# A change to a kernel

A Trainium2 kernel in raw Bass. Each change is traced through the code before it is run; then its result is given, and at the end why.

## The inputs

From the reference program:

~~~python
D_MODEL = 2048
BATCH = 1
SEQ = 512
DEPTH = 1
DEC_BATCH = 8
DEC_SEQ = 8
PAST_LEN = 4096
PAGE_SIZE = 128
HEAD_DIM = 128
N_Q_HEADS = 8
N_KV_HEADS = 2
ATTN_W = N_Q_HEADS * HEAD_DIM
KV_W = N_KV_HEADS * HEAD_DIM
LRU_W = D_MODEL // 2
N_LRU_BLOCKS = 8
LRU_BLOCK = LRU_W // N_LRU_BLOCKS
CONV_W = 4
LRU_C = 8.0
MIX_W = ATTN_W + LRU_W
IN_W = ATTN_W + 2 * KV_W + 2 * LRU_W
D_FF = 4 * D_MODEL
WINDOW = 128
ATTN_BLOCK = WINDOW
N_BUCKETS = 32
MAX_DISTANCE = 128
N_META = 16
EPS = 1e-6
kernel_name = "hymba_griffin_swa_sink_hybrid_step"
_drawn_inputs = setup_inputs
def setup_inputs(seed: int = 0) -> dict:
    key = jax.random.key(seed)
    ks = jax.random.split(key, 32)
    f32 = jnp.float32
    def nrm(k, shape, scale):
        return jax.random.normal(k, shape, f32) * scale
    kv_buf = min(WINDOW, PAST_LEN)
    u = jax.random.uniform(ks[15], (DEPTH, LRU_W), f32, 0.9, 0.999)
    a0 = u ** (1.0 / LRU_C)
    lru_lambda = jnp.log(a0) - jnp.log1p(-a0)
    return {
        "x_prompt": nrm(ks[0], (BATCH, SEQ, D_MODEL), 1.0),
        "x_sample": nrm(ks[1], (DEC_BATCH, DEC_SEQ, D_MODEL), 1.0),
        "cache_k_win": nrm(ks[2], (DEPTH, DEC_BATCH, kv_buf, N_KV_HEADS, HEAD_DIM), 1.0),
        "cache_v_win": nrm(ks[3], (DEPTH, DEC_BATCH, kv_buf, N_KV_HEADS, HEAD_DIM), 1.0),
        "state_conv": nrm(ks[4], (DEPTH, DEC_BATCH, CONV_W - 1, LRU_W), 1.0),
        "state_lru": nrm(ks[5], (DEPTH, DEC_BATCH, LRU_W), 0.5),
        "meta_tokens": nrm(ks[6], (N_META, D_MODEL), 1.0),
        "norm_mix_g": 1.0 + nrm(ks[7], (DEPTH, D_MODEL), 0.02),
        "w_in": nrm(ks[8], (DEPTH, D_MODEL, IN_W), D_MODEL ** -0.5),
        "conv_w": nrm(ks[9], (DEPTH, CONV_W, LRU_W), CONV_W ** -0.5),
        "conv_b": nrm(ks[10], (DEPTH, LRU_W), 0.01),
        "w_gate_a": nrm(ks[11], (DEPTH, N_LRU_BLOCKS, LRU_BLOCK, LRU_BLOCK), LRU_BLOCK ** -0.5),
        "b_gate_a": nrm(ks[12], (DEPTH, LRU_W), 0.01),
        "w_gate_x": nrm(ks[13], (DEPTH, N_LRU_BLOCKS, LRU_BLOCK, LRU_BLOCK), LRU_BLOCK ** -0.5),
        "b_gate_x": nrm(ks[14], (DEPTH, LRU_W), 0.01),
        "lru_lambda": lru_lambda,
        "attn_sinks": nrm(ks[16], (DEPTH, N_Q_HEADS), 1.0),
        "rel_bias": nrm(ks[17], (N_BUCKETS, N_Q_HEADS), 0.5),
        "attn_out_g": 1.0 + nrm(ks[18], (DEPTH, ATTN_W), 0.02),
        "rec_out_g": 1.0 + nrm(ks[19], (DEPTH, LRU_W), 0.02),
        "w_out": nrm(ks[20], (DEPTH, MIX_W, D_MODEL), MIX_W ** -0.5),
        "norm_mlp_g": 1.0 + nrm(ks[21], (DEPTH, D_MODEL), 0.02),
        "w_up": nrm(ks[22], (DEPTH, D_MODEL, D_FF), D_MODEL ** -0.5),
        "w_down": nrm(ks[23], (DEPTH, D_FF, D_MODEL), D_FF ** -0.5),
        "final_norm_g": 1.0 + nrm(ks[24], (D_MODEL,), 0.02),
    }
def setup_inputs(seed=0):
    import zlib
    import numpy as np
    out = dict(_drawn_inputs(seed))
    spreads = {}
    factors = {'b_gate_a': 24.069,
     'b_gate_x': 8.0,
     'attn_sinks': 8.0,
     'attn_out_g': 72.186,
     'rec_out_g': 68.452,
     'norm_mlp_g': 13.315,
     'final_norm_g': 22.616}
    for name, (base, spread) in spreads.items():
        noise = np.random.default_rng([zlib.crc32(name.encode()), seed]).standard_normal(out[name].shape)
        drawn = base * np.exp(spread * noise) if base else spread * noise
        out[name] = __import__('jax').numpy.asarray(drawn.astype(out[name].dtype))
    for name, factor in factors.items():
        out[name] = (out[name] * factor).astype(out[name].dtype)
    return out
~~~

## The kernel

This version passes the check below. Parts that the changes do not touch are left out, as marked.

~~~python
from contextlib import ExitStack
import numpy as np
import concourse.bass as bass
from concourse import mybir
F32 = mybir.dt.float32
F32R = mybir.dt.float32r
ALU = mybir.AluOpType
ACT = mybir.ActivationFunctionType
AX = mybir.AxisListType
P = 128
D_MODEL = 2048
SEQ = 512
META = 16
# ... lines 14 to 16 left out
KV = 2
GQ = HEADS // KV
WINDOW = 128
LRU_W = 1024
NB = LRU_W // P
# ... lines 22 to 26 left out
TP = META + SEQ
TS = DEC_B * DEC_T
T = TP + TS
HALF = T // 2
TA = T - META
HA = TA // 2
KT = D_MODEL // P
BANK = 512
SEQ_S = HIST + DEC_T
CONV_IN = HIST + TP + DEC_B * SEQ_S
LT = CONV_IN - HIST
LH = LT // 2
S0 = TP + HIST
SLAB_K = 8
SLAB = SLAB_K * P
RING = 4
# ... lines 43 to 45 left out
SLABS_IN = SLABS_REC + SLABS_QKV
SLABS_OUT = KT * 2
# ... lines 48 to 54 stand in the diff
MASKED = -1e30
GY = 384
# ... lines 57 to 59 left out
_COLS = [("g_mix", KT), ("conv_w", CONV_W * NB), ("conv_b", NB), ("b_a", NB), ("b_x", NB), ("lam", NB),
         ("g_att", HEADS), ("g_rec", NB), ("g_mlp", KT), ("g_fin", KT), ("sink_p", HEADS), ("sink_s", KV),
# ... lines 62 to 71 left out
UP = D_FF // (2 * P)
DEPTH = KT // 2
DOWN = UP + DEPTH - 1
TILES2 = UP + DOWN
QSLOTS = DEPTH + 1
HW = HA
CW = 4 * HW
def window(v):
    if v < UP:
        return list(range(DEPTH))
    t = v - UP
    return list(range(max(0, t - DEPTH + 1), min(t + 1, UP)))
# ... lines 84 to 89 stand in the diff
    return j if v < UP else DEPTH + j
SUMMED = range(1, DEPTH + 1)
# ... lines 92 to 94 left out
X_OPERAND = [0, 1, 2, 5, 4, 3, 6]
# ... lines 96 to 126 left out
        self.eng, self.sem, self.base, self.k = eng, sem, 0, 0
# ... lines 128 to 135 left out
def hymba_layer(nc, weights, x_t, params, consts, rel_bias, onehot, gy_mask, w_gates, cache_kt, cache_v,
# ... lines 137 to 149 left out
    def sb(name, shape, dt, offset):
        return nc.alloc_sbuf_tensor_at(name, [P] + shape, dt, offset=offset)
# ... lines 152 to 154 left out
    CB = CW * 4
    quads_at = region(QSLOTS * QUAD)
    stage_at = region(4 * CB)
# ... lines 158 to 179 left out
    quad = sb("quad", [QSLOTS, 2, 7, HW], F32R, quads_at)
    stage = sb("stage", [2, 4, HW], F32, stage_at)
# ... lines 182 to 187 stand in the diff
    w_pair = sb("w_pair", [3, 2, SLAB_K, P], F32R, pairs_at)
    ramp = sb("ramp", [3, 4, HW], F32, quads_at + 6 * QUAD)
    fin = sb("fin", [3, 4, HW], F32, quads_at + 3 * QUAD)
    fin_b = sb("fin_b", [3, 4, HW], F32, quads_at + 4 * QUAD)
    fin_sq = sb("fin_sq", [4, HW], F32, stage_at + 2 * CB)
    fin_acc = sb("fin_acc", [4, HW], F32, stage_at + 3 * CB)
# ... lines 194 to 197 left out
    def home(v):
        b = HOME[v]
        if b < 2:
            return stage[:, b, :, :]
        if b < 5:
            return ramp[:, b - 2, :, :]
        return fin[:, b - 5, :, :] if b < 8 else fin_b[:, b - 8, :, :]
# ... lines 205 to 212 left out
    acc = small("acc", [T])
    sq = small("sq", [2, T])
# ... lines 215 to 220 left out
    rn_rec, rn_att = mlp_a, mlp_b
# ... lines 222 to 249 left out
    half_out = sb("half_out", [T], F32, stage_at)
# ... lines 251 to 254 left out
    ps = ctx.enter_context(nc.psum_tensor("ps", [P, 8, BANK], F32))
    def sem(name):
        return ctx.enter_context(nc.semaphore(name))
# ... lines 258 to 269 left out
    slab_used = sem("slab_used")
    group_out = sem("group_out")
# ... lines 272 to 279 left out
    diag_ready = sem("diag_ready")
    spread_ready = sem("spread_ready")
    sp_atanh = sem("sp_atanh")
    rb_ready = sem("rb_ready")
# ... lines 284 to 301 left out
    rec_squared = sem("rec_squared")
    rec_added = sem("rec_added")
    rec_scaled = sem("rec_scaled")
# ... lines 305 to 316 left out
    h_half = sem("h_half")
    h_ready = sem("h_ready")
    h_squared = sem("h_squared")
    h_added = sem("h_added")
    e21_ready = sem("e21_ready")
    h_stored = sem("h_stored")
    blk_landed = [sem(f"blk_landed{i}") for i in range(6)]
    wh_ready = sem("wh_ready")
    wl_ready = sem("wl_ready")
# ... lines 326 to 330 left out
    seeded = sem("seeded")
    relu_ready = sem("relu_ready")
# ... lines 333 to 339 stand in the diff
    quad_lo = sem("quad_lo")
    diff_ready = sem("diff_ready")
# ... lines 342 to 345 left out
    diff_lo = sem("diff_lo")
# ... lines 347 to 357 left out
    def col(name, i=0, n=1):
        a = COL[name][0]
        return par[:, a + i:a + i + n]
    def dcol(name, i):
        return par[:, bass.ds(i + COL[name][0], 1)]
    def acc_pair(b, width=HA):
        return ps[:, 2 * b:2 * b + 2, 0:width]
    def live(buf, k=None):
        return halves(buf[:, META:T] if k is None else buf[:, k, META:T])
    def live_at(flat, k):
        return flat[:, bass.ds(k * T + META, TA)]
    def sample(buf, at):
        return buf[:, at:at + DEC_B * SEQ_S].rearrange("p (b t) -> p b t", b=DEC_B)
    rec_f = rec[:, :, :].rearrange("p k t -> p (k t)")
# ... lines 372 to 376 left out
    def halves(ap):
        return ap.rearrange("p (h n) -> p h n", h=2)
    def h_tile(m):
        return h_f[:, bass.ds(m * TA, TA)] if not isinstance(m, int) else h_res[:, m, :]
    def w_block(v, b):
        return blk[:, (4 * v + b) % 6, 0:len(window(v)) * P]
    def w_operand(v, i):
        flat = w_t2[:, 0:len(window(v)) * P] if i == 3 else w_block(v, [0, 3, 3, None, 0, 1, 2][i])
        return flat.rearrange("p (k n) -> p k n", n=P)
    def w_half(v, i, lo):
        return w_pair[:, (7 * v + i) % 3, lo, 0:len(window(v)), :]
    def quad_src(n):
        return quad_in[:, (n % 2 if n < DEPTH else 1), :, :]
    def quad_slot(n):
        return UP_SLOT[n] if n < DEPTH else (n - 1) % QSLOTS
# ... lines 392 to 398 stand in the diff
        if UP <= v < 2 * UP - 1:
            return DEPTH + v - UP + 1
# ... lines 401 to 409 left out
    def _(sp):
        def raw_load(i, slot, wait):
# ... lines 412 to 461 left out
        def base_load(v):
            t = v - UP
            if t < DEPTH:
                sp.wait_ge(h_stored, 48 * DEPTH)
# ... lines 466 to 468 left out
                sp.wait_ge(home_stored[HOME[v]], 16 * stores_before(v))
            sp.dma_start(home_flat(v), h_dram[t % DEPTH]).then_inc(base_landed[HOME[v]], 16)
# ... lines 471 to 476 stand in the diff
            if j not in SUMMED:
                sp.dma_start(quad_src(n).rearrange("p b n -> p (b n)"), hid_dram[j]).then_inc(hid_landed, 16)
                return
            sp.dma_start(quad_src(n)[:, 0:3, :].rearrange("p b n -> p (b n)"), hid_dram[j, :, 0:3 * HW]).then_inc(hid_landed, 16)
            if j != 2:
                sp.wait_ge(diff_lo, n if j in (1, 8) else n - 1)
# ... lines 483 to 537 left out
        sp.wait_ge(h_stored, 48 * DEPTH)
# ... lines 539 to 542 left out
    def _(pe):
        def products(slot, k, buf, kk, first, last, meta=False):
            c0, width = (0, HALF) if meta else (META, HA)
            wh, wl = w_hi[slot][:, k, :], w_lo[slot][:, k, :]
            for part, (w, lo) in enumerate(((wh, 0), (wh, 1), (wl, 0))):
                for half in range(2):
                    ins = nc.tensor.matmul(ps[:, 2 * buf + half, 0:width], w,
# ... lines 550 to 562 stand in the diff
            slab(s, slot, buf, 0, True, False, meta=meta)
            slab(s + 1, slot + 1, buf, 8, False, True, meta=meta)
        def token_sums(*parts, cols=NORM_ALL, bank=7):
            for t, c in enumerate(norm_blocks(cols)[0]):
                for j, part in enumerate(parts):
                    ins = nc.tensor.matmul(ps[:, bank, BANK - 8 + t:BANK - 7 + t], part[:, c:c + P], ones[:, 0:1],
                                           start=j == 0, stop=j == len(parts) - 1)
            ins.then_inc(sums_ready, 1)
        def spread(n, width=TA, bank=5):
            pe.wait_ge(diag_ready, n + 1)
            for i, c in enumerate(range(0, width, BANK)):
                w = min(BANK, width - c)
                ins = nc.tensor.matmul(ps[:, bank + i, 0:w], ones, diag[:, c:c + w], start=True, stop=True)
            ins.then_inc(spread_ready, 1)
        def spread_half(src, bank):
            nc.tensor.matmul(ps[:, bank, 0:HW], ones, src, start=True, stop=True).then_inc(spread_ready, 1)
# ... lines 579 to 581 left out
        def gates(n):
            pe.wait_ge(conv_ready, n + 1)
            pe.wait_ge(gate_landed, (n + 1) * 16)
            for gi in range(2):
                for half in range(2):
                    ins = nc.tensor.matmul(ps[:, 4 + 2 * gi + half, 0:LH], gate_w[:, gi, :],
# ... lines 588 to 609 left out
        slab(4, 0, 0, 0, True, False, meta=True)
# ... lines 611 to 613 left out
        slab(5, 1, 0, 8, False, True, meta=True)
# ... lines 615 to 727 left out
        slab(S_OUT, 0, 0, 8, True, True, rec_ready_k)
        pe.wait_ge(o_added, NU)
        token_sums(acc)
        pe.wait_ge(o_copied, NU)
# ... lines 732 to 750 stand in the diff
                pe.wait_ge(s1_ready, v)
            elif i == 2:
                pe.wait_ge(p4_ready, v)
            else:
                at = {1: 1, 3: 2, 4: 4, 5: 5, 6: 7}[i]
                pe.wait_ge(evac, EV[v - 1] + at)
        def product(v, i, quads, opens, closes):
            wh, wl = w_half(v, i, 0), w_half(v, i, 1)
            sow = not (v >= UP and i in SEEDED)
            for j in quads:
                k, slot = j - window(v)[0], quad_at(v, j)
                for step, (w, lo) in enumerate(((wh, 0), (wh, 1), (wl, 0))):
                    ins = nc.tensor.matmul(ps[:, i, 0:HW], w[:, k, :], quad[:, slot, lo, X_OPERAND[i], :],
                                           start=sow and opens and j == quads[0] and step == 0,
                                           stop=closes and j == quads[-1] and step == 2, skip_group_check=not sow)
# ... lines 766 to 796 stand in the diff
                return
            quads = window(v)
            newest = quad_number(v, quads[-1])
            for i in range(7):
                bank_free(v, i)
                pe.wait_ge(wl_ready, 7 * v + i + 1)
                if i == 0:
                    pe.wait_ge(quad_lo, newest + 1)
# ... lines 805 to 810 stand in the diff
            for t, c in enumerate(norm_blocks(NORM_HALF[0])[0]):
                at = BANK - 8 + 3 * (1 - half) + t
                ins = nc.tensor.matmul(ps[:, 7, at:at + 1], src[:, c:c + P], ones[:, 0:1], start=opens and t == 0, stop=True,
                                       skip_group_check=True)
            return ins
# ... lines 816 to 831 left out
    def _(act):
        def w_high(s, slot, free=True):
# ... lines 834 to 838 left out
        def root(n, blocks=5, at=nrm):
            act.wait_ge(var_ready, n + 1)
            nc.scalar.activation(at[:, 0, 0:blocks], at[:, 1, 0:blocks], ACT.Sqrt).then_inc(root_ready, 1)
# ... lines 842 to 1026 left out
        def square_h(m, slot):
            act.wait_ge(h_ready, m + 1)
            if isinstance(m, int) and m < 2:
                nc.scalar.activation(sq[:, m, META:T], h_tile(m), ACT.Square).then_inc(h_squared, 1)
            else:
                act.wait_ge(h_added, m - 1)
                nc.scalar.activation(sq[:, slot, META:T], h_tile(m), ACT.Square).then_inc(h_squared, 1)
        def store_h(j):
            act.wait_ge(e21_ready, j + 1)
            at = h_dram[j] if isinstance(j, int) else h_dram[bass.ds(j, 1)].rearrange("o p c -> (o p) c")
            act.dma_start(at[:, 0:HW], h_f[:, bass.ds(j * 2 * TA, HW)]).then_inc(h_stored, 16)
            act.dma_start(at[:, HW:3 * HW], h_f[:, bass.ds(j * 2 * TA + TA, TA)]).then_inc(h_stored, 16)
            act.dma_start(at[:, 3 * HW:CW], part[:, 3, :]).then_inc(h_stored, 16)
        def gain_h(n):
            if n >= 2:
                act.wait_ge(quad_lo, n - 1)
                act.wait_ge(diff_ready, 3 * (n - 1))
            nc.scalar.activation(quad_src(n)[:, 0:4:3, :], halves(h_tile(2 * n)), ACT.Copy,
# ... lines 1045 to 1078 stand in the diff
                    act.wait_ge(rb_ready, 5)
                else:
                    act.wait_ge(prod_done, 7 * (UP if n <= 2 * DEPTH else UP + n - DEPTH - 1))
            if EARLY <= n < DEPTH:
                nc.scalar.activation(quad[:, quad_slot(n), 0, 0, :], h_tile(2 * n)[:, 0:HW], ACT.Copy,
                                     scale=col("g_mlp", 2 * n))
                nc.scalar.activation(quad[:, quad_slot(n), 0, 1:3, :], halves(h_tile(2 * n + 1)), ACT.Copy,
                                     scale=col("g_mlp", 2 * n + 1)).then_inc(quad_hi, 1)
                return
            nc.scalar.activation(quad[:, quad_slot(n), 0, 0:3, :], quad_src(n)[:, 0:3, :], ACT.Copy).then_inc(quad_hi, 1)
        def diff_high(n):
            if n - DEPTH in SUMMED:
                act.wait_ge(s_landed[n % 2], 16 * ((n - DEPTH + 1) // 2))
            else:
                act.wait_ge(diff_ready, diffs_before(n + 1))
            nc.scalar.activation(quad[:, quad_slot(n), 0, 3:7, :], diff_buf(n), ACT.Copy).then_inc(diff_hi, 1)
        def w_round(v, i):
            if v >= TILES2:
                return
            o = 7 * v + i
            if o >= 3:
                act.wait_ge(prod_done, o - 2)
            else:
                act.wait_ge(slab_used, SLABS - 3 + [0, 1, 3][i])
            if i in (0, 1, 6):
                blk_wait(act, v, {0: 0, 1: 3, 6: 2}[i])
            else:
                act.wait_ge(w_summed, 4 * v + {4: 1, 3: 2, 2: 3, 5: 4}[i])
            nc.scalar.activation(w_half(v, i, 0), w_operand(v, i), ACT.Copy).then_inc(wh_ready, 1)
        def seed(v, i):
# ... lines 1109 to 1112 left out
                act.wait_ge(p4_ready, v)
            else:
# ... lines 1115 to 1120 stand in the diff
            act.wait_ge(prod_done, 7 * v + 1)
# ... lines 1122 to 1144 stand in the diff
                fin_square(v - 2 * UP)
            w_round(v + 1, 0)
            if more:
                seed(v + 1, 1)
                seed(v + 1, 2)
            w_round(v + 1, 1)
            if more:
                seed(v + 1, 5)
                seed(v + 1, 6)
            w_round(v + 1, 2)
# ... lines 1155 to 1165 left out
        with act.Fori(1, KT // 2 - TURN // 2) as j:
            for b in range(2):
                w_high(j * 4 + S_OUT + 4 + 2 * b, 2 * b)
                w_high(j * 4 + S_OUT + 5 + 2 * b, 2 * b + 1)
                square_h(j * 2 + b, b)
            store_h(j)
        gain_h(1)
        gain_h(2)
        for i in range(SLABS_OUT - TURN, SLABS_OUT):
            w_high(S_OUT + i, i % RING)
        quad_high(1)
# ... lines 1177 to 1207 stand in the diff
            if f == 0:
                act.wait_ge(diff_lo, DEPTH + UP)
                nc.scalar.activation(fin_acc[:, :, :], home(v), ACT.Square).then_inc(fin_squared, 1)
            else:
                if f > 1:
                    act.wait_ge(fin_added, f - 1)
                nc.scalar.activation(fin_sq[:, :, :], home(v), ACT.Square).then_inc(fin_squared, 1)
# ... lines 1215 to 1236 left out
    def _(pool):
        step = Steps(pool, pool_step)
        def w_low(s, slot, free=True):
# ... lines 1240 to 1274 left out
        def add_rec(n, first):
            pool.wait_ge(rec_squared, n + 1)
            if first:
                pool.wait_ge(sums_ready, 1)
                nc.gpsimd.tensor_copy(acc[:, META:T], sq[:, 0, META:T]).then_inc(rec_added, 1)
            else:
                pool.wait_ge(rec_added, n)
                nc.gpsimd.tensor_tensor(acc[:, META:T], acc[:, META:T], sq[:, 0, META:T], ALU.add).then_inc(rec_added, 1)
# ... lines 1283 to 1332 left out
        def add_h(m, slot):
            pool.wait_ge(h_squared, m + 1)
            if isinstance(m, int) and m == 0:
                pool.wait_ge(sums_ready, 3)
                nc.gpsimd.tensor_copy(acc[:, META:T], sq[:, 0, META:T]).then_inc(h_added, 1)
            else:
                pool.wait_ge(h_added, m)
                nc.gpsimd.tensor_tensor(acc[:, META:T], acc[:, META:T], sq[:, slot, META:T], ALU.add).then_inc(h_added, 1)
        for b in range(3):
            w_low(S_OUT + 4 + b, b)
        add_h(0, 0)
        w_low(S_OUT + 7, 3)
        add_h(1, 1)
        with pool.Fori(1, KT // 2 - TURN // 2) as j:
            for b in range(2):
                w_low(j * 4 + S_OUT + 4 + 2 * b, 2 * b)
                w_low(j * 4 + S_OUT + 5 + 2 * b, 2 * b + 1)
# ... lines 1350 to 1357 stand in the diff
            r = fin_rb[:, half:half + 1, :].to_broadcast([P, 2, HW])
            for f in range(3):
                y = home(2 * UP - 1 + f)[:, 2 * half:2 * half + 2, :]
                nc.gpsimd.tensor_tensor(y, y, r, ALU.mult).then_inc(y_pool_ready, 1)
    @block.vector
    def _(dve):
        step = Steps(dve, dve_step)
        v = nc.vector
        def diagonals(n, features, cols=NORM_ALL, bank=7, at=nrm, dst=diag):
# ... lines 1367 to 1369 left out
            root, var, r, a = (at[:, i, 0:nb] for i in range(4))
# ... lines 1371 to 1385 left out
        def spread_out(n, dst, cols=NORM_ALL, bank=5):
# ... lines 1387 to 1393 left out
        def rsqrt(n, features, dst, cols=NORM_ALL):
# ... lines 1395 to 1490 left out
        dve.wait_ge(slab_used, 3)
        with dve.Fori(0, NB) as n:
            rec_block(n)
        step.base, step.k = first_base + NB * STEPS_REC, 0
        with dve.Fori(0, KV) as j:
            for b in range(2):
# ... lines 1497 to 1507 stand in the diff
        v.tensor_tensor(live(q, 1), acc_pair(1), live(rb), ALU.mult).then_inc(group_out, 1)
        with dve.Fori(1, HEADS // 2 - 1) as j:
# ... lines 1510 to 1515 stand in the diff
            kind, i, g = UNITS[u]
            return (keys_of(i)[1], slice(0, GQ)) if kind == "prompt" else (P + TS, slice(0, 1))
        def front(u):
# ... lines 1519 to 1522 left out
            if u == 2:
                dve.wait_ge(slab_used, SLABS_IN)
# ... lines 1525 to 1527 left out
            if kind == "prompt":
# ... lines 1529 to 1531 left out
                dst = probs[u % 3][:, :, 0:nk]
            else:
                s_in, bias, sink = ps[:, b0, 0:nk], bias_s[:, i, g, :], col("sink_s", g)
                dst = probs[u % 3][:, 0, 0:nk]
# ... lines 1536 to 1556 left out
        for u in range(NU + 1):
            if u == 2:
                dve.wait_ge(slab_used, SLABS_IN)
                v.tensor_tensor(live(q, HEADS - 1), acc_pair(1), live(rb), ALU.mult).then_inc(group_out, 1)
# ... lines 1561 to 1563 left out
                norm(u - 1)
        for k in range(HEADS):
# ... lines 1566 to 1576 stand in the diff
            dve.wait_ge(h_ready, j * 2 + 2)
            v.tensor_tensor(part[:, 3, :], h_f[:, bass.ds(j * 2 * TA + HW, HW)], h_f[:, bass.ds(j * 2 * TA + TA + HW, HW)],
                            ALU.add).then_inc(e21_ready, 1)
        def quad_wait(n):
            if n < DEPTH:
                dve.wait_ge(u_ready, 2 * n + 2)
# ... lines 1583 to 1598 stand in the diff
            dve.wait_ge(diff_ready, diffs_before(n) + 2)
# ... lines 1600 to 1607 stand in the diff
            v.tensor_tensor(quad[:, quad_slot(n), 1, 3:7, :], diff_buf(n),
                            quad[:, quad_slot(n), 0, 3:7, :].bitcast(F32), ALU.subtract).then_inc(diff_lo, 1)
        def w_rest(u, i):
            if u >= TILES2:
                return
            dve.wait_ge(wh_ready, 7 * u + i + 1)
            v.tensor_tensor(w_half(u, i, 1), w_operand(u, i), w_half(u, i, 0).bitcast(F32), ALU.subtract).then_inc(wl_ready, 1)
        def w_sum(u, k):
            if u >= TILES2:
                return
            dst, a, b, waits = [(w_block(u, 0), w_block(u, 0), w_block(u, 1), 1),
# ... lines 1619 to 1644 left out
        def relu(u):
            dve.wait_ge(evac, EV[u + 1])
            c = home(u)
            for h in range(2):
                ch, r = c[:, 2 * h:2 * h + 2, :], rb[:, META + h * HW:META + (h + 1) * HW]
                ins = v.scalar_tensor_tensor(ch, ch, 0.0, r.rearrange("p (o n) -> p o n", o=1).to_broadcast([P, 2, HW]),
                                             ALU.max, ALU.mult)
            ins.then_inc(relu_ready, 1)
        def rb_half(h):
            dve.wait_ge(spread_ready, 4 + h)
            v.tensor_copy(rb[:, META + h * HW:META + (h + 1) * HW], ps[:, 7, 0:HW]).then_inc(rb_ready, 1)
        def unit(u):
# ... lines 1657 to 1664 stand in the diff
            dve.wait_ge(prod_done, 7 * u + 2)
            dve.wait_ge(s1_ready, u + 1)
            if u - 2 in SUMMED:
                dve.wait_ge(s_summed, 3 * (u - 2))
# ... lines 1669 to 1687 stand in the diff
            dve.wait_ge(p4_ready, u + 1)
            v.tensor_tensor(c[:, 3, :], part[:, 1, :], bank[4], ALU.subtract).then_inc(evac, 1)
            if u - 1 in SUMMED:
                hid_sums(u - 1)
            w_rest(u + 1, 0)
            w_sum(u + 1, 0)
            if u == TILES2 - 1:
                fin_add(6)
                fin_fold()
            dve.wait_ge(prod_done, 7 * u + 6)
            dve.wait_ge(evac, EV[u] + 3)
            v.tensor_tensor(c[:, 2, :], part[:, 3, :], bank[5], ALU.subtract).then_inc(evac, 1)
            w_sum(u + 1, 1)
            w_rest(u + 1, 1)
            if EVACS[u] == 7:
# ... lines 1703 to 1709 stand in the diff
            w_rest(u + 1, 2)
            w_sum(u + 1, 3)
            if 2 * UP < u < 2 * UP + 6:
                fin_add(u - 2 * UP)
        def fin_add(f):
# ... lines 1715 to 1717 left out
            v.tensor_tensor(fin_acc[:, :, :], fin_acc[:, :, :], fin_sq[:, :, :], ALU.add).then_inc(fin_added, 1)
        def fin_fold():
            dve.wait_ge(fin_added, 6)
# ... lines 1721 to 1742 stand in the diff
        diff_low(0)
        with dve.Fori(1, KT // 2 - TURN // 2) as j:
# ... lines 1745 to 1747 left out
        quad_diff(1)
        first = SLABS_OUT - 2 * TURN
# ... lines 1750 to 1791 stand in the diff
        root, var, r, a = (nrm_b[:, i, 0:6] for i in range(4))
        dve.wait_ge(sums_ready, 5)
        v.tensor_scalar(var, ps[:, 7, BANK - 8:BANK - 2], 1.0 / D_MODEL, EPS, ALU.mult, ALU.add).then_inc(var_ready, 1)
        dve.wait_ge(var_ready, 5)
        dve.wait_ge(root_ready, 5)
        step(v.reciprocal(r, root))
# ... lines 1798 to 1929 left out
~~~

## The check

Each version is built for the chip and then run in the instruction-level simulator with its race detector on. The run must end, and the outputs must be finite and agree with the reference within bounds. A version can fail by a data race, a semaphore race, a deadlock, NaN or inf, wrong values, a read of memory that it has not written, or a refusal by the build. The simulator fills memory that was never written with NaN and refuses most reads of bytes that still belong to an earlier tile.

## Change 1, to the kernel above

~~~diff
--- before.py
+++ after.py
@@ -48,7 +48,6 @@
 S_OUT = SLABS_IN
 SLABS = SLABS_IN + SLABS_OUT
 G_OUT = 2 * NB + HEADS + 2 * KV
-G_MLP = G_OUT + 2 * KT
 NORM_X, NORM_ALL = (0, T), (META, TA)
 NORM_HALF = [(0, HA), (HA, HA)]
 SCALE = 128 ** -0.5
@@ -84,6 +83,7 @@
 UP_SLOT = [8, 0, 1, 5, 2, 3, 4, 6]
 EARLY = 4
 TURN = 4
+HEAD = 4
 def quad_at(v, j):
     return UP_SLOT[j] if v < UP else (DEPTH - 1 + j) % QSLOTS
 def quad_number(v, j):
@@ -182,6 +182,7 @@
     quad_in = sb("quad_in", [2, 4, HW], F32, stage_at + CB)
     diff = sb("diff", [4, HW], F32, stage_at + 3 * CB)
     diff_b = sb("diff_b", [4, HW], F32, quads_at + 5 * QUAD)
+    late = sb("late", [2, 6, HW], F32, stage_at + CB)
     part = sb("part", [4, HW], F32, sums_at)
     blk = sb("blk", [6, SLAB], F32, blocks_at)
     w_t2 = sb("w_t2", [SLAB], F32, t2_at)
@@ -333,7 +334,7 @@
     hid_squared = sem("hid_squared")
     home_stored = [sem(f"home_stored{i}") for i in range(2 + 3)]
     base_landed = [sem(f"base_landed{i}") for i in range(HOMES)]
-    a21_ready = sem("a21_ready")
+    rec_head = sem("rec_head")
     u_ready = sem("u_ready")
     hid_landed = sem("hid_landed")
     quad_hi = sem("quad_hi")
@@ -392,7 +393,7 @@
     def diff_buf(n):
         if n - DEPTH in (2, 4, 6):
             return diff_b[:, :, :]
-        return quad_in[:, 0, :, :] if EARLY < n < DEPTH and n % 2 else diff[:, :, :]
+        return late[:, n % 2, 0:4, :] if EARLY <= n < DEPTH else diff[:, :, :]
     def quad_formed(v):
         if v == UP - 12:
             return DEPTH
@@ -471,6 +472,8 @@
         def hid_load(j):
             n = DEPTH + j
             sp.wait_ge(quad_lo, n)
+            if j == 0:
+                sp.wait_ge(diff_lo, DEPTH)
             if j - 1 not in SUMMED:
                 sp.wait_ge(diff_ready, diffs_before(n))
             sp.wait_ge(home_stored[HOME[j]], 16 * (stores_before(j) + 1))
@@ -550,13 +553,15 @@
                                            act_tile(lo, kk)[:, c0 + half * width:c0 + (half + 1) * width],
                                            start=first and part == 0, stop=last and part == 2)
             return ins
-        def slab(s, slot, buf, k0, first, last, ready=None, meta=False):
+        def slab(s, slot, buf, k0, first, last, ready=None, meta=False, head=None):
             pe.wait_ge(hi_ready, s + 1)
             pe.wait_ge(lo_ready, s + 1)
             for k in range(SLAB_K):
                 if ready is not None:
                     ready(k)
                 ins = products(slot, k, buf, k0 + k, first and k == 0, last and k == SLAB_K - 1, meta)
+                if k == head:
+                    ins.then_inc(rec_head, 1)
             ins.then_inc(slab_used, 1)
         def group(g, s, slot, buf, meta=False):
             pe.wait_ge(group_out, g - 1)
@@ -732,19 +737,30 @@
         slab(S_OUT + 1, 1, 1, 8, True, True)
         spread(2)
         for b in range(2):
-            pe.wait_ge(group_out, G_OUT + b + 1)
+            pe.wait_ge(h_half, b + 1)
             slab(S_OUT + 2 + b, 2 + b, b, 0, True, True, att_ready_k if b == 0 else None)
+        pe.wait_ge(group_out, G_OUT + 1)
         with pe.Fori(1, KT // 2 - TURN // 2) as j:
             for b in range(4):
-                pe.wait_ge(group_out, j * 4 + G_OUT + b - 1)
+                if b % 2:
+                    pe.wait_ge(group_out, j * 2 + (G_OUT + b // 2))
+                else:
+                    pe.wait_ge(h_half, j * 2 + b // 2)
                 slab(j * 4 + S_OUT + b, b, b % 2, 8 - 8 * (b % 2), True, True)
         for i in range(SLABS_OUT - 2 * TURN, SLABS_OUT):
-            pe.wait_ge(group_out, G_OUT + i - 1)
-            slab(S_OUT + i, i % RING, i % 2, 0 if i < SLABS_OUT - TURN else 8, True, True)
+            m = i - (SLABS_OUT - 2 * TURN) + KT - TURN
+            if m == KT - TURN:
+                pe.wait_ge(h_half, m)
+            elif m < KT + 2:
+                pe.wait_ge(group_out, G_OUT + m - 1)
+            else:
+                pe.wait_ge(h_ready, m - 5)
+            slab(S_OUT + i, i % RING, i % 2, 0 if i < SLABS_OUT - TURN else 8, True, True,
+                 head=HEAD if i == SLABS_OUT - 1 else None)
         def bank_free(v, i):
             if v == 0:
                 if i < 4:
-                    pe.wait_ge(group_out, G_MLP - 1 + i // 2)
+                    pe.wait_ge(h_ready, KT - 1 + i // 2)
             elif v >= UP and i in SEEDED:
                 pe.wait_ge(seeded, 4 * (v - UP) + SEEDED.index(i) + 1)
             elif i == 0:
@@ -766,31 +782,30 @@
             if closes:
                 ins.then_inc(prod_done, 1)
         def first_unit():
-            for i in range(3):
-                bank_free(0, i)
-                pe.wait_ge(wl_ready, i + 1)
-                if i == 0:
-                    pe.wait_ge(quad_lo, EARLY)
-                product(0, i, list(range(EARLY)), True, False)
-            for j in range(EARLY, DEPTH):
-                pe.wait_ge(quad_lo, j + 1)
-                for i in range(3):
-                    product(0, i, [j], False, j == DEPTH - 1)
-                if j == DEPTH - 2:
-                    pe.wait_ge(h_added, KT)
-                    token_sums(acc)
-            for i in range(3, 7):
-                bank_free(0, i)
-                pe.wait_ge(wl_ready, i + 1)
-                if i == 3:
-                    pe.wait_ge(diff_lo, DEPTH)
-                product(0, i, window(0), True, True)
-                if i == 4:
-                    pe.wait_ge(diag_ready, 4)
-                    spread_half(acc[:, 0:HW], 7)
-                if i == 5:
-                    pe.wait_ge(rb_ready, 4)
-                    spread_half(acc[:, HW:TA], 7)
+            early, late_q = list(range(EARLY)), list(range(EARLY, DEPTH))
+            for i0, landed in ((0, quad_lo), (3, diff_lo)):
+                trio = range(i0, i0 + 3)
+                for i in trio:
+                    bank_free(0, i)
+                    pe.wait_ge(wl_ready, i + 1)
+                    if i == i0:
+                        pe.wait_ge(landed, EARLY)
+                    product(0, i, early, True, False)
+                for j in late_q[:-2]:
+                    pe.wait_ge(landed, j + 1)
+                    for i in trio:
+                        product(0, i, [j], False, False)
+                pe.wait_ge(landed, DEPTH - 1)
+                product(0, i0, late_q[-2:-1], False, False)
+                pe.wait_ge(landed, DEPTH)
+                product(0, i0, late_q[-1:], False, True)
+                for i in trio[1:]:
+                    product(0, i, late_q[-2:], False, True)
+            pe.wait_ge(h_added, KT)
+            token_sums(acc)
+            bank_free(0, 6)
+            pe.wait_ge(wl_ready, 7)
+            product(0, 6, window(0), True, True)
         def unit(v):
             if v == 0:
                 first_unit()
@@ -805,6 +820,12 @@
                 if i == 3:
                     pe.wait_ge(diff_lo, newest + 1)
                 product(v, i, quads, True, True)
+                if v == 1 and i == 0:
+                    pe.wait_ge(diag_ready, 4)
+                    spread_half(acc[:, 0:HW], 7)
+                if v == 1 and i == 1:
+                    pe.wait_ge(rb_ready, 4)
+                    spread_half(acc[:, HW:TA], 7)
         for v in range(TILES2):
             unit(v)
         def column_sums(src, half, opens=False):
@@ -1045,34 +1066,37 @@
                                  scale=col("g_mlp", 2 * n)).then_inc(u_ready, 1)
             nc.scalar.activation(quad_src(n)[:, 1:3, :], halves(h_tile(2 * n + 1)), ACT.Copy,
                                  scale=col("g_mlp", 2 * n + 1)).then_inc(u_ready, 1)
-        def gain_a21(n):
-            if n == DEPTH - 1:
-                act.wait_ge(diff_ready, 3 * EARLY + 1)
-            nc.scalar.activation(part[:, (n - EARLY) % 3, :], h_tile(2 * n)[:, HW:TA], ACT.Copy, scale=col("g_mlp", 2 * n))\
-                .then_inc(a21_ready, 1)
-        def gain_psum(n):
-            act.wait_ge(quad_lo, n)
-            act.wait_ge(diff_ready, 3 * n)
-            nc.scalar.activation(ps[:, 4, 0:HW], h_tile(2 * n)[:, 0:HW], ACT.Copy, scale=col("g_mlp", 2 * n))\
-                .then_inc(u_ready, 1)
-            nc.scalar.activation(ps[:, 5:7, 0:HW], halves(h_tile(2 * n + 1)), ACT.Copy, scale=col("g_mlp", 2 * n + 1))\
-                .then_inc(u_ready, 1)
+        def gain_late(n):
+            if n == 4:
+                act.wait_ge(quad_lo, 4)
+                act.wait_ge(diff_ready, 3 * 4)
+            elif n == 6:
+                act.wait_ge(h_half, KT)
+            else:
+                act.wait_ge(diff_lo, n - 1)
+            act.wait_ge(h_ready, 2 * n + 2)
+            dst = (home(0)[:, 0:4:3, :], home(0)[:, 1:3, :]) if n == 6 else (late[:, n % 2, 2:6:3, :], late[:, n % 2, 3:5, :])
+            nc.scalar.activation(dst[0], halves(h_tile(2 * n)), ACT.Copy, scale=col("g_mlp", 2 * n)).then_inc(u_ready, 1)
+            nc.scalar.activation(dst[1], halves(h_tile(2 * n + 1)), ACT.Copy, scale=col("g_mlp", 2 * n + 1)).then_inc(u_ready, 1)
         def quad_high(n):
             if n < EARLY:
                 act.wait_ge(u_ready, 2 * n + 2)
                 if n in (1, 2):
                     act.wait_ge(slab_used, SLABS - TURN)
                 if n == 3:
-                    act.wait_ge(h_stored, 48 * 4)
+                    act.wait_ge(h_stored, 48 * 6)
                     act.wait_ge(e21_ready, 4)
             elif n < DEPTH:
-                act.wait_ge(slab_used, SLABS)
                 if n == 4:
-                    act.wait_ge(group_out, G_MLP)
+                    act.wait_ge(rec_head, 1)
+                    act.wait_ge(group_out, G_OUT + KT)
+                else:
+                    act.wait_ge(slab_used, SLABS)
                 if n == DEPTH - 1:
-                    act.wait_ge(h_stored, 48 * DEPTH)
-                    act.wait_ge(u_ready, 2 * n + 2)
-                    act.wait_ge(diff_ready, 3 * n)
+                    act.wait_ge(h_stored, 48 * (DEPTH - 1))
+                    act.wait_ge(u_ready, 2 * n)
+                    act.wait_ge(quad_lo, n)
+                    act.wait_ge(h_ready, KT)
             else:
                 act.wait_ge(hid_landed, 16 * (n - DEPTH + 1))
                 if n == DEPTH:
@@ -1115,6 +1139,9 @@
                 act.wait_ge(evac, EV[v - 1] + {1: 1, 5: 5, 6: EVACS[v - 1]}[i])
             nc.scalar.activation(ps[:, i, 0:HW], home(v)[:, {1: 0, 2: 3, 5: 2, 6: 1}[i], :], ACT.Copy,
                                  scale=1.0 if i in (1, 2) else -1.0).then_inc(seeded, 1)
+        def square_hid(u):
+            act.wait_ge(relu_ready, u + 1)
+            nc.scalar.activation(home(u), home(u), ACT.Square).then_inc(hid_squared, 1)
         def unit(v):
             n = quad_formed(v)
             more = UP <= v + 1 < TILES2
@@ -1122,23 +1149,26 @@
             if v >= 1:
                 act.wait_ge(evac, EV[v - 1] + 2)
             nc.scalar.activation(part[:, 0, :], ps[:, 0, 0:HW], ACT.Copy).then_inc(s1_ready, 1)
-            w_round(v, 3)
-            w_round(v, 4)
-            if v == 0:
-                root(3)
-            if 1 <= v <= UP:
-                act.wait_ge(relu_ready, v)
-                nc.scalar.activation(home(v - 1), home(v - 1), ACT.Square).then_inc(hid_squared, 1)
+            if v >= 1:
+                w_round(v, 3)
+                w_round(v, 4)
+            if 2 <= v <= UP:
+                square_hid(v - 1)
             if n is not None:
                 quad_high(n)
             if v == TILES2 - 1:
                 fin_square(6)
-            w_round(v, 5)
+            if v >= 1:
+                w_round(v, 5)
             act.wait_ge(prod_done, 7 * v + 3)
             if v >= 1:
                 act.wait_ge(evac, EV[v - 1] + 4)
             nc.scalar.activation(part[:, 1, :], ps[:, 2, 0:HW], ACT.Copy).then_inc(p4_ready, 1)
             w_round(v, 6)
+            if v == 0:
+                root(3)
+            if v == 1:
+                square_hid(0)
             if n is not None:
                 diff_high(n)
             if 2 * UP <= v < TILES2 - 1:
@@ -1177,31 +1207,33 @@
         diff_high(1)
         quad_high(2)
         gain_h(3)
+        square_h(KT - 4, 0)
         diff_high(2)
+        quad_high(3)
         w_round(0, 0)
-        square_h(KT - 4, 0)
-        quad_high(3)
+        diff_high(3)
         square_h(KT - 3, 1)
         store_h(KT // 2 - 2)
-        diff_high(3)
+        gain_late(4)
         w_round(0, 1)
         square_h(KT - 2, 0)
-        for n in range(EARLY, DEPTH - 1):
-            gain_a21(n)
-        gain_psum(4)
+        gain_late(5)
+        gain_late(6)
+        quad_high(4)
         w_round(0, 2)
-        quad_high(4)
+        quad_high(5)
+        quad_high(6)
+        square_h(KT - 1, 1)
+        quad_high(7)
+        store_h(KT // 2 - 1)
         diff_high(4)
-        gain_psum(5)
-        quad_high(5)
-        square_h(KT - 1, 1)
-        store_h(KT // 2 - 1)
-        gain_a21(DEPTH - 1)
+        w_round(0, 3)
         diff_high(5)
-        for n in range(6, DEPTH):
-            gain_psum(n)
-            quad_high(n)
-            diff_high(n)
+        w_round(0, 4)
+        gain_late(7)
+        diff_high(6)
+        w_round(0, 5)
+        diff_high(7)
         def fin_square(f):
             v = 2 * UP - 1 + f
             act.wait_ge(evac, EV[v + 1])
@@ -1350,8 +1382,6 @@
                 add_h(j * 2 + b, b)
         for i in range(SLABS_OUT - TURN, SLABS_OUT):
             w_low(S_OUT + i, i % RING)
-        for m in range(KT - 4, KT):
-            add_h(m, m % 2)
         pool.wait_ge(fin_scaled, 6)
         for half in (1, 0):
             pool.wait_ge(fin_rb_ready, 2 - half)
@@ -1497,11 +1527,8 @@
                 dve.wait_ge(slab_used, j * 4 + SLABS_REC + 2 * b + 2)
                 v.tensor_tensor(halves(kv_f[:, bass.ds((j * 2 + b) * T, T)]), acc_pair(b, HALF),
                                 halves(rb[:, :]), ALU.mult).then_inc(group_out, 1)
-        with dve.Fori(0, NB) as n:
-            tile = live_at(rec_f, n)
-            dve.wait_ge(rec_squared, n + 1)
-            v.tensor_scalar(tile, tile, dcol("g_rec", n), None, ALU.mult).then_inc(rec_scaled, 1)
         rsqrt(1, LRU_W, rn_rec)
+        dve.wait_ge(rec_squared, NB)
         dve.wait_ge(slab_used, SLABS_REC + 4 * KV + 2)
         v.tensor_tensor(live(q, 0), acc_pair(0), live(rb), ALU.mult).then_inc(group_out, 1)
         dve.wait_ge(slab_used, SLABS_REC + 4 * KV + 4)
@@ -1510,6 +1537,11 @@
             for b in range(2):
                 dve.wait_ge(slab_used, j * 4 + SLABS_REC + 4 * KV + 2 * b + 2)
                 v.tensor_tensor(halves(live_at(q_f, j * 2 + b)), acc_pair(b), live(rb), ALU.mult).then_inc(group_out, 1)
+                for i in range(2):
+                    n = (j - 1) * 4 + (2 * b + i)
+                    tile = live_at(rec_f, n)
+                    v.scalar_tensor_tensor(tile, tile, dcol("g_rec", n), rn_rec[:, META:T], ALU.mult, ALU.mult)\
+                        .then_inc(rec_scaled, 1)
         dve.wait_ge(slab_used, SLABS_IN - 2)
         v.tensor_tensor(live(q, HEADS - 2), acc_pair(0), live(rb), ALU.mult).then_inc(group_out, 1)
         def unit_rows(u):
@@ -1566,11 +1598,14 @@
             dve.wait_ge(xhi_ready, KT + NB + k + 1)
             v.scalar_tensor_tensor(act_tile(1, k)[:, META:T], q[:, k, META:T], col("g_att", k), act_tile(0, k)[:, META:T].bitcast(F32),
                                    ALU.mult, ALU.subtract).then_inc(xlo_ready, 1)
-        def add_half(i, buf, tile, rn, done):
+        def add_scaled(i, buf, tile, done):
             dve.wait_ge(slab_used, i + (S_OUT + 1))
-            v.tensor_tensor(live(half_out), acc_pair(buf), live(rn), ALU.mult).then_inc(group_out, 1)
-            dve.wait_ge(group_out, i + (G_OUT + 1))
-            v.tensor_tensor(tile, tile, half_out[:, META:T], ALU.add).then_inc(done, 1)
+            v.tensor_tensor(halves(tile), halves(tile), acc_pair(buf), ALU.add).then_inc(done, 1)
+        def add_half(i, buf, m, done):
+            dve.wait_ge(slab_used, i + (S_OUT + 1))
+            v.tensor_tensor(live(half_out), acc_pair(buf), live(rn_att), ALU.mult).then_inc(group_out, 1)
+            dve.wait_ge(group_out, m + (G_OUT + 1))
+            v.tensor_tensor(h_tile(m), h_tile(m), half_out[:, META:T], ALU.add).then_inc(done, 1)
         def base_sum(j):
             if not isinstance(j, int) or j > 0:
                 dve.wait_ge(h_stored, j * 48)
@@ -1583,16 +1618,16 @@
             else:
                 dve.wait_ge(hid_landed, 16 * (n - DEPTH + 1))
         def quad_diff(n):
-            turned = EARLY <= n < DEPTH
-            if turned:
-                dve.wait_ge(a21_ready, n - EARLY + 1)
             quad_wait(n)
             if n >= 1:
-                dve.wait_ge(diff_lo, n - 1 if EARLY < n < DEPTH else n)
+                dve.wait_ge(diff_lo, n - 1 if EARLY <= n < DEPTH else n)
             d = diff_buf(n)
-            a11, a12, a1122 = (ps[:, 4, 0:HW], ps[:, 5, 0:HW], ps[:, 4:7:2, 0:HW]) if turned else \
-                (quad_src(n)[:, 0, :], quad_src(n)[:, 1, :], quad_src(n)[:, 0:3:2, :])
-            a21 = part[:, (n - EARLY) % 3:(n - EARLY) % 3 + 1, :] if turned else quad_src(n)[:, 3:4, :]
+            if EARLY <= n < DEPTH and n != 6:
+                u = late[:, n % 2]
+                a11, a12, a1122, a21 = u[:, 2, :], u[:, 3, :], u[:, 2:5:2, :], u[:, 5:6, :]
+            else:
+                u = home(0) if n == 6 else quad_src(n)
+                a11, a12, a1122, a21 = u[:, 0, :], u[:, 1, :], u[:, 0:3:2, :], u[:, 3:4, :]
             v.tensor_tensor(d[:, 0:2, :], a1122, a21.to_broadcast([P, 2, HW]), ALU.subtract).then_inc(diff_ready, 1)
             dve.wait_ge(diff_ready, diffs_before(n) + 1)
             v.scalar_tensor_tensor(d[:, 2, :], d[:, 1, :], -1.0, a11, ALU.mult, ALU.subtract).then_inc(diff_ready, 1)
@@ -1600,8 +1635,14 @@
             v.scalar_tensor_tensor(d[:, 3, :], a12, -1.0, d[:, 2, :], ALU.mult, ALU.subtract).then_inc(diff_ready, 1)
         def quad_low(n):
             dve.wait_ge(quad_hi, n + 1)
-            x = ps[:, 4:7, 0:HW] if EARLY <= n < DEPTH else quad_src(n)[:, 0:3, :]
-            v.tensor_tensor(quad[:, quad_slot(n), 1, 0:3, :], x, quad[:, quad_slot(n), 0, 0:3, :].bitcast(F32), ALU.subtract)\
+            if EARLY <= n < DEPTH:
+                hi, lo = (quad[:, quad_slot(n), i] for i in range(2))
+                v.scalar_tensor_tensor(lo[:, 0, :], h_tile(2 * n)[:, 0:HW], col("g_mlp", 2 * n), hi[:, 0, :].bitcast(F32),
+                                       ALU.mult, ALU.subtract)
+                v.scalar_tensor_tensor(lo[:, 1:3, :], halves(h_tile(2 * n + 1)), col("g_mlp", 2 * n + 1),
+                                       hi[:, 1:3, :].bitcast(F32), ALU.mult, ALU.subtract).then_inc(quad_lo, 1)
+                return
+            v.tensor_tensor(quad[:, quad_slot(n), 1, 0:3, :], quad_src(n)[:, 0:3, :], quad[:, quad_slot(n), 0, 0:3, :].bitcast(F32), ALU.subtract)\
                 .then_inc(quad_lo, 1)
         def diff_low(n):
             dve.wait_ge(diff_hi, n + 1)
@@ -1657,8 +1698,9 @@
             c = home(u)
             n, d = quad_formed(u), diff_formed(u)
             bank = [ps[:, i, 0:HW] for i in range(7)]
-            w_rest(u, 3)
-            if 1 <= u <= UP:
+            if u >= 1:
+                w_rest(u, 3)
+            if 2 <= u <= UP:
                 relu(u - 1)
             if d is not None and d - DEPTH not in SUMMED:
                 quad_diff(d)
@@ -1669,19 +1711,24 @@
             if u < UP and u >= 2:
                 dve.wait_ge(home_stored[HOME[u]], 16 * stores_before(u))
             v.tensor_tensor(c[:, 0, :], bank[1], part[:, 0, :], ALU.add).then_inc(evac, 1)
-            w_rest(u, 4)
+            if u >= 1:
+                w_rest(u, 4)
             if n is not None:
                 quad_low(n)
-            if u == 0:
-                diagonals(3, D_MODEL, dst=acc)
-            w_rest(u, 5)
+            if u == 1:
+                rb_half(0)
+            if u >= 1:
+                w_rest(u, 5)
             dve.wait_ge(prod_done, 7 * u + 4)
             v.tensor_tensor(part[:, 2, :], bank[3], part[:, 0, :], ALU.add).then_inc(evac, 1)
             w_rest(u, 6)
             if n is not None:
                 diff_low(n)
             if u == 0:
-                rb_half(0)
+                dve.wait_ge(h_stored, 48 * DEPTH)
+            if u == 1:
+                rb_half(1)
+                relu(0)
             dve.wait_ge(prod_done, 7 * u + 5)
             dve.wait_ge(evac, EV[u] + 2)
             v.scalar_tensor_tensor(part[:, 3, :], bank[4], -1.0, part[:, 2, :], ALU.mult, ALU.subtract).then_inc(evac, 1)
@@ -1703,7 +1750,7 @@
                 dve.wait_ge(evac, EV[u] + 5)
                 v.tensor_tensor(c[:, 3, :], c[:, 3, :], c[:, 2, :], ALU.subtract).then_inc(evac, 1)
             if u == 0:
-                rb_half(1)
+                diagonals(3, D_MODEL, dst=acc)
             dve.wait_ge(prod_done, 7 * u + 7)
             v.tensor_tensor(c[:, 1, :], part[:, 3, :], bank[6], ALU.subtract).then_inc(evac, 1)
             w_sum(u + 1, 2)
@@ -1721,22 +1768,21 @@
             v.tensor_tensor(fin_sum[:, :, :], fin_acc[:, 0:4:2, :], fin_acc[:, 1:4:2, :], ALU.add).then_inc(fin_summed, 1)
         dve.wait_ge(rec_lo_ready, NB)
         dve.wait_ge(h_landed[0], 16)
-        add_half(0, 0, h_tile(0), rn_rec, h_half)
+        add_scaled(0, 0, h_tile(0), h_half)
         rsqrt(2, LRU_W, rn_att)
-        dve.wait_ge(h_half, 1)
-        add_half(1, 1, h_tile(1), rn_rec, h_half)
+        add_scaled(1, 1, h_tile(1), h_half)
         for b in range(2):
             dve.wait_ge(h_half, 2)
             if b == 1:
                 dve.wait_ge(h_ready, 1)
-            add_half(2 + b, b, h_tile(b), rn_att, h_ready)
+            add_half(2 + b, b, b, h_ready)
         for i in range(1, 4):
             dve.wait_ge(h_landed[i], 16)
         def add_tile(m, i):
             dve.wait_ge(h_ready, m)
-            add_half(i, 0, h_tile(m), rn_rec, h_half)
+            add_scaled(i, 0, h_tile(m), h_half)
             dve.wait_ge(h_half, m + 1)
-            add_half(i + 1, 1, h_tile(m), rn_att, h_ready)
+            add_half(i + 1, 1, m, h_ready)
         base_sum(0)
         quad_diff(0)
         quad_low(0)
@@ -1750,42 +1796,58 @@
         def add_att(m):
             i = first + m - (KT - TURN)
             dve.wait_ge(h_half, m)
-            add_half(i, i % 2, h_tile(m), rn_att, h_half)
+            add_half(i, i % 2, m, h_half)
         def add_rec(m):
             i = first + TURN + m - (KT - TURN)
             dve.wait_ge(h_half, KT)
             dve.wait_ge(h_ready, m)
-            add_half(i, i % 2, h_tile(m), rn_rec, h_ready)
+            add_scaled(i, i % 2, h_tile(m), h_ready)
+        def add_square(m):
+            dve.wait_ge(h_squared, m + 1)
+            dve.wait_ge(h_added, m)
+            v.tensor_tensor(acc[:, META:T], acc[:, META:T], sq[:, m % 2, META:T], ALU.add).then_inc(h_added, 1)
         for m in range(KT - TURN, KT):
             add_att(m)
         quad_low(1)
         diff_low(1)
         quad_diff(2)
         quad_low(2)
+        add_rec(KT - 4)
         diff_low(2)
-        add_rec(KT - 4)
-        w_rest(0, 0)
-        w_sum(0, 0)
+        quad_diff(3)
+        add_square(KT - 4)
+        quad_low(3)
         add_rec(KT - 3)
         base_sum(KT // 2 - 2)
-        quad_diff(3)
-        quad_low(3)
+        w_rest(0, 0)
         diff_low(3)
+        w_sum(0, 0)
+        add_square(KT - 3)
+        quad_diff(4)
         add_rec(KT - 2)
         w_sum(0, 1)
         w_rest(0, 1)
+        add_square(KT - 2)
         w_sum(0, 2)
-        quad_diff(4)
+        quad_low(4)
         add_rec(KT - 1)
         base_sum(KT // 2 - 1)
-        quad_low(4)
         w_rest(0, 2)
+        quad_low(5)
+        quad_low(6)
         diff_low(4)
-        for n in range(5, DEPTH):
-            quad_diff(n)
-            quad_low(n)
-            diff_low(n)
+        quad_low(7)
+        quad_diff(5)
+        w_rest(0, 3)
         w_sum(0, 3)
+        diff_low(5)
+        quad_diff(6)
+        w_rest(0, 4)
+        add_square(KT - 1)
+        diff_low(6)
+        quad_diff(7)
+        w_rest(0, 5)
+        diff_low(7)
         for u in range(TILES2):
             unit(u)
         starts, rest = norm_blocks(NORM_HALF[0])
~~~

### Trace

1. The hunks in diff order.
- Constants: `G_MLP` removed, `HEAD = 4` added. `late` [2,6,HW] is laid at `stage_at + CB`. `a21_ready` becomes `rec_head`.
- `diff_buf` uses `late` for n = 4..7. `hid_load(0)` gains a wait on `diff_lo`.
- PE: `slab` gets `head`, and the output slabs wait on `h_half`, `group_out` or `h_ready`. `first_unit` is regrouped into two trios, with `token_sums(acc)` before product 6. The `spread_half` calls move to unit 1.
- ACT: `gain_late` replaces `gain_psum`/`gain_a21`, and the `quad_high` waits change. In `unit(0)`, rounds 3 to 5 leave, and `root(3)` moves behind `w_round(v, 6)`. `square_hid` is split out and the prologue is reordered.
- Pool: the last four `add_h` are removed.
- DVE: `rn_rec` is folded into the rec scaling, and `add_scaled` and `add_square` are added. `quad_diff`/`quad_low` take new sources. In `unit`, `rb_half` and `relu(0)` move to u = 1, and `diagonals(3)` moves late in u = 0. The prologue is reordered.

2. Output slabs: do the new counts still free PSUM pairs 0 and 1? `G_OUT` = 16+8+4 = 28, and `add_half` now raises `group_out` once per tile m. At j=1, b=0, pair 0 was last filled by slab 2 (att, m=0). The added `pe.wait_ge(group_out, G_OUT + 1)` covers it. At b=1 the wait is G_OUT+2, which is att m=1. At j=5, b=2 the wait is `h_half` 11, which is rec m=10, the last user of pair 0. In the tail, i=24 waits `h_half` 12, i=25 waits G_OUT+12, i=28 waits G_OUT+15, and i=30 waits `h_ready` 13 (rec 12). `bank_free(0, 0)` waits `h_ready` 15, which is slab 30. All match.

3. Rec scaling: does n run past NB = 8? `dve.Fori(1, HEADS // 2 - 1)` gives j = 1, 2, so n = (j-1)*4 + 2b + i runs 0..7. `dve.wait_ge(rec_squared, NB)` stands before the overwrites. The consumer of `rec_scaled` is in lines left out, so nothing is concluded about its place.

4. `late`: does overlaying `u` (rows 2:6) and `d` (rows 0:4) destroy an input? d[0:2] reads rows 2, 4 and 5. d[2] reads a11 at row 2 and writes the same row elementwise. d[3] does the same with a12 at row 3. No input is lost.
Size is 2*6*288*4 = 13824 bytes, which is exactly 3 CB, so it ends at the stage's end. `late[0]` lies over `quad_in[0]` and half of `quad_in[1]`; `gain_late(4)` waits `quad_lo` 4 and `diff_ready` 12. `late[1]` rows 2:6 lie on `diff`; `gain_late(5)` waits `diff_lo` 4. `quad_diff(6)` rewrites `late[0]` after `diff_lo` 5, which is `diff_low(4)`. These close.

5. `gain_late(6)` writes `home(0)`, and `half_out` sits at `stage_at`. Is `half_out` still read, if home 0 is there? Its last reader is `add_att(15)`, whose increment takes `h_half` to 2+10+4 = 16, and `act.wait_ge(h_half, KT)` waits for it.

6. `add_square`: `sq` slots alternate. `square_h(14, 0)` waits `h_added` 13, which is `add_square(12)`. The two engines raising `h_added` are ordered by `dve.wait_ge(h_added, m)`, with Pool ending at 12.

7. `quad_high(4)` starts after k = 4 of the last slab instead of its end. Whether slot 2 overlies activation tiles 13..15 depends on offsets that are left out. `quad_high(7)` before `store_h(7)` has the same dependence.

8. Prologue, ACT against DVE. DVE `quad_low(4)` needs `quad_hi` 5, and ACT reaches `quad_high(4)` through `gain_late(5)` (`diff_lo` 4, done) and `gain_late(6)` (`h_half` 16, done). ACT `quad_high(7)` needs `quad_lo` 7, and DVE does `quad_low(6)` with no further ACT input. ACT `w_round(0, 3)` has o = 3 and waits `prod_done` 1. PE reaches that after `quad_lo` 8 and `wl_ready` 1, and DVE issues `quad_low(7)` before `w_rest(0, 3)`. ACT `gain_late(7)` needs `diff_lo` 6, that is `diff_low(5)`, already issued. The prologue completes.

9. Unit 0 on ACT. Six rounds (0..5) were issued in the prologue, so `wh_ready` = 6. In `unit(0)`, rounds 3, 4 and 5 are skipped by `if v >= 1`. After `prod_done` 3 come `p4_ready` and `w_round(0, 6)`, which waits `prod_done` 4; PE gives that from the second trio. Now `wh_ready` = 7. Next is `root(3)`, whose first line is `act.wait_ge(var_ready, n + 1)`, so it waits for `var_ready` 4. Only after it does ACT reach `w_round(v + 1, 0)`, the eighth raise of `wh_ready`.

10. Who raises `var_ready` to 4? Norms 0, 1 and 2 give three. The last norm raises it and then does `dve.wait_ge(var_ready, 5)`, so the fourth belongs to norm 3, `diagonals(3, D_MODEL, dst=acc)` on DVE. Its body is partly left out, but the matching index 3 in `root(3)` and the final count of 5 fix it.

11. Where does DVE issue it in `unit(0)`? The order is `w_rest(0, 6)`, the waits for `prod_done` 5, part 3, `p4_ready`, then `w_rest(u + 1, 0)`. That is `w_rest(1, 0)`, which waits `dve.wait_ge(wh_ready, 7 * 1 + 0 + 1)`, i.e. 8. `diagonals(3, ...)` stands further down, after `w_rest(u + 1, 1)` and the `EVACS[u] == 7` block.

12. Can another instruction break this? `wh_ready` is raised in `w_round`, and `w_round(1, 0)` is called only from ACT's `unit(0)`, behind `root(3)`. Each engine meets its waits in program order. ACT holds at `var_ready` 4, which needs DVE's `diagonals(3)`. DVE holds at `wh_ready` 8, which needs ACT's `w_round(1, 0)`. PE can finish `token_sums` and product 6 without changing either count. In the old order `root(3)` followed `w_round(v, 4)`, and `diagonals` stood after `w_rest(u, 4)` and before `w_rest(u, 5)`, so no such cycle existed. The Trainium skill's page on debugging hangs names this kind, an unsatisfiable set of semaphore waits.

13. Remaining places: unit 1 places `spread_half` 0 after product 0, and `rb_half(0)` precedes DVE's wait for `prod_done` 11, so that pairing is plausible, but it is never reached.

14. Ranking: the cycle of steps 9 to 12 is met on every schedule in unit 0, by waits that are printed. The slot overlays of step 7 are only open questions. The forecast is a hang, with ACT at `root(3)` and DVE at `w_rest(1, 0)`.

Verdict before the run: it deadlocks (chance of passing: 3 in 100).

### Result

The version deadlocked.

~~~text
DeadlockException: Deadlock detected!
simulate(): machine quiescent with 7 timeline(s) still parked — deadlock:
  Core 0: DVE waits for ACT, ACT waits for DVE.
  The program has branches, so an instruction said to be still to come may never run.
  Core 0: DVE is stuck at I-20497 (TensorTensor, kernel.py:1655): wh_ready (Sem182) is 7 and must be >= 8. ACT I-16551 (Activation, kernel.py:1131) would add 1, but comes 2 instructions after I-16548, where ACT is stuck; 489 more instructions would add to it.
  Core 0: ACT is stuck at I-16548 (Activation, kernel.py:862): var_ready (Sem132) is 3 and must be >= 4. DVE I-20512 (TensorScalarPtr, kernel.py:1402) would add 1, but comes 9 instructions after I-20497, where DVE is stuck; 1 more instruction would add to it.
  Core 0: SP is stuck at I-191 (DMACopy, kernel.py:454): wl_ready (Sem183) is 7 and must be >= 12. DVE I-20497 (TensorTensor, kernel.py:1655) would add 1, but DVE is stuck at it; 489 more instructions would add to it.
  Core 0: PE is stuck at I-4048 (EventSemaphore, just before kernel.py:779): wl_ready (Sem183) is 7 and must be >= 8. DVE I-20497 (TensorTensor, kernel.py:1655) would add 1, but DVE is stuck at it; 489 more instructions would add to it.
  Core 0: PL is stuck at I-19544 (EventSemaphore, just before kernel.py:1391): fin_scaled (Sem223) is 0 and must be >= 6. ACT I-18820 (Activation, kernel.py:1251) would add 1, but comes 1459 instructions after I-16548, where ACT is stuck; 13 more instructions would add to it.
~~~

## Trying a fix

Steps 9 to 12 found it: ACT holds at var_ready 3 of 4, DVE at wh_ready 7 of 8. `root(3)` must follow `w_round(v + 1, 1)` but precede `w_round(v + 1, 2)`, which awaits `w_sum(1, 2)`. Separately, `relu(0)` reads `rb` straight after `rb_half(1)`; it needs rb_ready 5.

~~~diff
--- before.py
+++ after.py
@@ -1166,6 +1166,4 @@
             nc.scalar.activation(part[:, 1, :], ps[:, 2, 0:HW], ACT.Copy).then_inc(p4_ready, 1)
             w_round(v, 6)
-            if v == 0:
-                root(3)
             if v == 1:
                 square_hid(0)
@@ -1179,4 +1177,6 @@
                 seed(v + 1, 2)
             w_round(v + 1, 1)
+            if v == 0:
+                root(3)
             if more:
                 seed(v + 1, 5)
@@ -1729,4 +1729,5 @@
             if u == 1:
                 rb_half(1)
+                dve.wait_ge(rb_ready, 5)
                 relu(0)
             dve.wait_ge(prod_done, 7 * u + 5)
~~~

ACT now raises wh_ready to 9 before `root(3)`, so DVE passes `w_rest(1, 0)` and `w_rest(1, 1)` and reaches `diagonals(3)`. Its `w_sum(1, 2)` then frees `w_round(1, 2)`. The added wait orders both halves of `rb` before `relu(0)`; the count 5 matches `quad_high`. The remaining risk is a hidden race in the slot overlays of step 7, whose offsets are left out, or one between `late` and the homes. Chance of passing: 77 in 100.

The patched version passed the check.

The run confirms that the patched version completes and passes; it was not run on a chip. The move of `root(3)` cures the cycle and keeps the late `diagonals(3)`. "must follow `w_round(v + 1, 1)`" holds only while `diagonals(3)` stays put: placing that ahead of `w_rest(u + 1, 0)` in unit 0 is another place to mend. The `rb_ready` wait was not tested alone, so its need is not proven.

## Why change 1 failed

The deciding rule comes from the code and the message: each engine meets its waits in program order, so a raise that the partner waits for must not stand behind a wait that is met only by a raise the partner issues after that wait of its own. Before the change `root(3)` stood behind round 4 and `diagonals` behind `w_rest(u, 4)`, ahead of `w_rest(u, 5)`, so they met. A chip would hang too.

The trace in hindsight. Steps 9 to 12 decided it.

Step 8 is false at "PE reaches that after `quad_lo` 8 and `wl_ready` 1": the early products of the whole first trio come first, so the first `prod_done` needs `wl_ready` 3. `w_rest(0, 2)` precedes `quad_low(7)`, so the conclusion stands, and the message shows the prologue passed.

Step 1 is false that `relu(0)` moves to u = 1: the old `if 1 <= u <= UP:` already ran it there, and the change only moves it later in that unit. Step 13 passed over the result of that move: `relu(0)` reads `rb` right after `rb_half(1)` writes it. Its own wait, on `evac` up to `EV[1]`, counts raises of unit 0 alone; before the change `rb_half(1)` stood ahead of the last of those. The patched version adds a wait on `rb_ready`, though no run tested its absence past the stall.

Step 10 rested on the left-out body of `diagonals`; I-20512 settles it. Step 7's overlays of left-out offsets are unchanged in the patched version, which ran clean in the simulator; that settles nothing for a chip.

To carry over. When a handshake between two in-order engines is moved among other handshakes of the same pair, write both queues side by side and check that each raise the partner waits for stands ahead of any wait that is met only by a raise the partner issues after that wait of its own.
